# A change to a kernel

A Trainium2 kernel in raw Bass. Each change is traced through the code before it is run; then its result is given, and at the end why.

## The inputs

From the reference program:

~~~python
D_MODEL = 1024
BATCH = 1
SEQ = 128
DEPTH = 2
DEC_BATCH = 1
DEC_SEQ = 512
PAST_LEN = 128
GRID_W = 64
H_A = 4
D_A = 64
H_B = 4
D_B = 128
CONV_K = 5
CHUNK = 64
H_C = 4
D_C = 128
WIN_R = 8
WIN_C = 16
N_EXPERTS = 16
D_EXPERT = 1024
EC_FACTOR = 2
Q_BLOCK = 128
ROPE_BASE = 10000.0
EPS = 1e-6
NEG = -1e30
W_A = H_A * 2 * D_A
W_B = H_B * D_B
W_C = H_C * D_C
SPLIT_SIZES = (W_A, W_A, W_A,
               W_B, W_B, W_B, W_B,
               2 * H_B, 2 * H_B,
               W_C, W_C, W_C,
               D_MODEL, D_MODEL, D_MODEL)
D_IN = 3 * W_A + 4 * W_B + 4 * H_B + 3 * W_C + 3 * D_MODEL
kernel_name = 'hybrid_diffusion_prefix_trunk_step'
_drawn_inputs = setup_inputs
def setup_inputs(seed: int = 0) -> dict:
    key = jax.random.key(seed)
    keys = iter(jax.random.split(key, 40))
    def nrm(shape, scale):
        return jax.random.normal(next(keys), shape, jnp.float32) * scale
    D = D_MODEL
    dt = jnp.exp(jax.random.uniform(next(keys), (DEPTH, 2, H_B), jnp.float32, math.log(1e-3), math.log(1e-1)))
    return {
        'x_prompt': nrm((BATCH, SEQ, D), 1.0),
        'x_sample': nrm((DEC_BATCH, DEC_SEQ, D), 1.0),
        'c': nrm((DEC_BATCH, D), 1.0),
        'cache_diff_k': nrm((DEC_BATCH, DEPTH, PAST_LEN, H_A, 2 * D_A), 1.0),
        'cache_diff_v': nrm((DEC_BATCH, DEPTH, PAST_LEN, H_A, 2 * D_A), 1.0),
        'cache_na_k': nrm((DEC_BATCH, DEPTH, PAST_LEN, H_C, D_C), 1.0),
        'cache_na_v': nrm((DEC_BATCH, DEPTH, PAST_LEN, H_C, D_C), 1.0),
        'state_delta': nrm((DEC_BATCH, DEPTH, 2, H_B, D_B, D_B), 0.1),
        'c_ctx': nrm((D,), 1.0),
        'w_ada': nrm((DEPTH, D, 6 * D), 0.5 * D ** -0.5),
        'b_ada': nrm((DEPTH, 6 * D), 0.02),
        'g_norm1': 1.0 + nrm((DEPTH, D), 0.02),
        'g_norm2': 1.0 + nrm((DEPTH, D), 0.02),
        'w_in': nrm((DEPTH, D, D_IN), D ** -0.5),
        'conv_w': nrm((DEPTH, CONV_K, 3 * W_B), CONV_K ** -0.5),
        'a_log': jnp.log(jax.random.uniform(next(keys), (DEPTH, 2, H_B), jnp.float32, 1.0, 16.0)),
        'dt_bias': jnp.log(jnp.expm1(dt)),
        'g_onorm': 1.0 + nrm((DEPTH, D_B), 0.02),
        'lam_qk': nrm((DEPTH, 4, D_A), 0.1),
        'g_subln': 1.0 + nrm((DEPTH, 2 * D_A), 0.02),
        'rpb': nrm((DEPTH, H_C, 2 * WIN_R - 1, 2 * WIN_C - 1), 0.1),
        'w_br_a': nrm((DEPTH, W_A, D), W_A ** -0.5),
        'w_br_b': nrm((DEPTH, W_B, D), W_B ** -0.5),
        'w_br_c': nrm((DEPTH, W_C, D), W_C ** -0.5),
        'w_out': nrm((DEPTH, D, D), D ** -0.5),
        'w_router': nrm((DEPTH, D, N_EXPERTS), D ** -0.5),
        'w_e_gate': nrm((DEPTH, N_EXPERTS, D, D_EXPERT), D ** -0.5),
        'w_e_up': nrm((DEPTH, N_EXPERTS, D, D_EXPERT), D ** -0.5),
        'w_e_down': nrm((DEPTH, N_EXPERTS, D_EXPERT, D), D_EXPERT ** -0.5),
        'g_final': 1.0 + nrm((D,), 0.02),
    }
def setup_inputs(seed=0):
    import zlib
    import numpy as np
    out = dict(_drawn_inputs(seed))
    spreads = {}
    factors = {'cache_na_k': 3.719,
     'cache_na_v': 3.182,
     'state_delta': 3.342,
     'g_norm2': 6.615,
     'g_onorm': 8.0,
     'g_subln': 8.0,
     'rpb': 64.0,
     'g_final': 8.555}
    for name, (base, spread) in spreads.items():
        noise = np.random.default_rng([zlib.crc32(name.encode()), seed]).standard_normal(out[name].shape)
        drawn = base * np.exp(spread * noise) if base else spread * noise
        out[name] = __import__('jax').numpy.asarray(drawn.astype(out[name].dtype))
    for name, factor in factors.items():
        out[name] = (out[name] * factor).astype(out[name].dtype)
    return out
~~~

## The kernel

This version passes the check below. Parts that the changes do not touch are left out, as marked.

~~~python
import math
from contextlib import ExitStack
import numpy as np
import concourse.bass as bass
from concourse import mybir
F32 = mybir.dt.float32
U32 = mybir.dt.uint32
ALU = mybir.AluOpType
ACT = mybir.ActivationFunctionType
AX = mybir.AxisListType.X
P = 128
D = 1024
# ... lines 13 to 15 left out
T = TS + TP
NT = T // P
NTS = TS // P
H = 4
BR = H * P
# ... lines 21 to 131 left out
for _n, _w in [("ident", P), ("eps", 1), ("fold", NE), ("tri", 2 * P), ("strict", 2 * P), ("eye32", 32), ("n32", P),
# ... lines 133 to 136 left out
def constants():
# ... lines 138 to 142 left out
    put("ident", np.eye(P))
# ... lines 144 to 148 left out
    for qt in (0, 1, NTS - 1):
        col = qt * COLS + np.arange(P)[:, None] % COLS
        cs = np.clip(col - WIN_C // 2, 0, GRID_W - WIN_C)
        w = qt * COLS - COLS // 2 + np.arange(WINK)[None, :]
# ... lines 153 to 234 left out
AUNITS = [(-1, NTS)] + [(h, qt) for h in range(H) for qt in range(NTS)]
NA = len(AUNITS)
# ... lines 237 to 256 left out
def build(nc, A, O):
    with ExitStack() as ctx:
        sig = Signals(nc, ctx)
        def sb(name, words):
            return ctx.enter_context(nc.sbuf_tensor(name, [P, words], F32))
# ... lines 262 to 283 left out
        ident = C("ident")
# ... lines 285 to 317 left out
        aV = at(12800, (NT, BR))
# ... lines 319 to 321 left out
        cval = [at(15872 + 1024 * i, (H, P)) for i in range(2)]
# ... lines 323 to 325 left out
        combx = [at(21504 + 512 * i, (NTS, P)) for i in range(2)]
        aT = at(22528, (NT, TS))
        bmt = [at(o, (4, GROWS * WINK)) for o in (25088, 15360)]
        ktp = at(26112, (BR,))
        rot = xflat[:, 512 * (NSTAGE + 1):512 * (NSTAGE + 1) + TS]
        osq = at(23552, (P,))
        sq1, rt1 = at(19968, (H, T)), at(22528, (H, T))
        merged = at(7680, (KD, T))
        lstage = [[xflat[:, 512 * j:512 * j + 512] for j in range(5)], [at(10240 + 512 * j, (512,)) for j in range(5)]]
        gsig = [xflat[:, 0:4 * T].rearrange("p (k t) -> p k t", k=4)] + [at((17408, 12800)[i % 2], (4, T)) for i in range(5)]
        brs, brsp = at(15360, (2, TS)), at(16384, (H, TP))
        xtmp, xtmpp = at(0, (2, TS)), at(2 * TS, (2, H, TP))
        sqp = at(13056, (KD, TP))
        wr2 = at(14080, (2 * KD * NE + NE,))
        wsh, wsum = at(2048, (KD, 2, NE)), at(2304, (2, NE))
        XE = [at(20992 + KD * (SLS + SLOTP) * i, (KD, SLS + SLOTP)) for i in range(2)]
        picked = [at(22528 + D * i, (D,)) for i in range(NROWS)]
        h2tok = at(15872, (NT, D))
        ring += [at(3072, (4096,)), at(15872, (4096,)), xflat[:, 0:4096]]
        aff = at(25600, (NT, NE))
        affs = at(25680, (NT, NE))
        affK, affT = at(26240, (T,)), at(14464, (T,))
        best, slot = at(25760, (SL + 16,)), at(25856, (SL + 16,))
        gsam, gpro = at(25952, (NE,)), at(25968, (NE,))
        hid, hidp = at(12288, (512,)), at(12800, (256,))
        hidT, hidTp = at(13056, (4, 2, SLS)), at(13568, (2, 4, SLOTP))
        Y = [at(D * i, (D,)) for i in range(NROWS)]
        ysum = [at(3072 + D * t + 1024 * (t == NTS), (D,)) for t in range(NT)]
        iota, onehot = at(9856, (T,)), at(9216, (T,))
        gates, gatep = at(15104, (512,)), at(15616, (256,))
        xrow = hT.rearrange("p k t -> p (k t)").rearrange("p (t d) -> p t d", t=NT)
        frow = at(10496, (D,))
        ysq = at(NS, (D,))
        cond = at(5120, (2, KD))
        ps = [ctx.enter_context(nc.psum_tensor(f"unit{i}", [P, 512], F32)) for i in range(2)]
        work = ctx.enter_context(nc.psum_tensor("work", [P, 6 * 512], F32))
        W = [work[:, 512 * i:512 * i + 512] for i in range(6)]
        SCORED = [(work[:, 1536 * i:1536 * i + T], work[:, 1536 * i + 2 * TS - TP:1536 * i + 3 * TS]) for i in range(2)]
        MAIN, CTX = (slice(0, TS), slice(TP, T)), (slice(TS, T), slice(0, TP))
        RPW = WINK + COLS
        scr = nc.dram_tensor("rpb_scratch", [DEPTH, H * (2 * WIN_R - 1), COLS * RPW], F32).ap()
        spill = nc.dram_tensor("spill", [DEPTH, len(SPILLED) + len(LATE), P, H * T], F32).ap()
        h2rows = [nc.dram_tensor(f"h2_rows{l}", [T, D], F32).ap() for l in range(DEPTH)]
        moesum = [nc.dram_tensor(f"moe_sum{l}", [T, D], F32).ap() for l in range(DEPTH)]
        gscr = nc.dram_tensor("decay_sums", [DEPTH, 2 * NT * H * P], F32).ap()
        nscr = nc.dram_tensor("delta_lower", [DEPTH, 2 * NT, 2, P, H * P], F32).ap()
        xspill = nc.dram_tensor("x_spill", [DEPTH, P, KD * T], F32).ap()
        rpt = vrow[0:H * (2 * WIN_R - 1), 0:RPW]
        def h4(ap):
            return ap[:, :].rearrange("p (h c) -> p h c", h=H)
        def tile_t(t):
            return slice(t * P, (t + 1) * P)
        def block_rows(a, s):
            b = 3 - s if a else s
            return slice(NB * b, NB * b + NB)
        def columns(ap, a):
            v = ap.rearrange("p (b a c) -> p a b c", b=NTS, a=2)
            if a < NTS - 1:
                at0 = COLS // 2 + COLS * a
                return [(slice(0, P), v[:, :, :, at0:at0 + COLS])]
# ... lines 386 to 391 stand in the diff
        nega = sc[:, 0:8]
        gg, beta, gt1, gt2 = [sc[:, 8 + 40 * i:48 + 40 * i] for i in range(4)]
        gsum = sc[:, 256:336]
        gcum, glast, eg, egl, kds, bk1 = [sc[:, 256 + 40 * i:296 + 40 * i] for i in range(6)]
        bk2, bexp = gt2, gt1
        ssk, ssq = sc[:, 168:188], sc[:, 496:516]
        rk = sc[:, 200:220]
        def by_tile(x):
            return x.rearrange("p (d t h) -> p t d h", d=2, t=NT)
        def both(x):
            return x.unsqueeze(1).to_broadcast([P, 2, NT * H])
        def of(x, d, t):
            return x[:, 20 * d + 4 * t:20 * d + 4 * t + 4]
        lamc = sc[:, 188:189]
        lam4 = sc[:, 189:193]
        mx, nm, rs, cf = [[stat[:, 16 * i + a:16 * i + b] for i in range(2)] for a, b in ((0, 4), (4, 6), (6, 10), (10, 12))]
        mxp, nmp, rsp, cfp = [stat[:, 32 + 8 * i:40 + 8 * i] for i in range(4)]
        orms = sc[:, 220:240]
        sof = sc[:, 240:245]
        rstd = sc[:, 245:250]
        slotu = ctx.enter_context(nc.sbuf_tensor("slotu", [P, SL + NE], U32))
        rank, token = slotu[0:NE, 0:SL], slotu[0:SL, SL:SL + NE]
        first_prompt = slotu[0:SLP, 0:1]
        block = ctx.enter_context(nc.Block())
        @block.sync
        def _(sp):
            def slot_free(c):
                l, q = c // LAYER_CHUNKS, c % LAYER_CHUNKS
                s = slot_of(c)[0]
                if q < PRE_CHUNKS + MRING and s == 3:
                    sp.wait_ge(sig["unit_computed"], unit_no(l, "wo"))
                elif q < PRE_CHUNKS + MRING and s == 4:
# ... lines 424 to 435 left out
            for l in range(DEPTH):
# ... lines 437 to 477 left out
                def store_late(i):
                    to = spill[l, len(SPILLED) + i].rearrange("p (h t) -> p h t", h=H)
                    for j in range(5):
                        sp.wait_ge(sig["late_emptied"], 5 * (2 * l + i) + j + 1)
# ... lines 482 to 501 left out
                back(flat(aV), "va", 0, "v_loaded")
                load_plan(last + 3)
                sp.wait_ge(sig["v_loaded"], 16 * (11 * l + 1))
                sp.dma_start(O["new_diff_v"][0, l].rearrange("t h d -> t (h d)"), aV[:, NTS, :])\
# ... lines 506 to 516 left out
                sp.dma_start(aV[:, NTS, :], rows[NTS]).then_inc(sig["prompt_v_loaded"], 16)
                for a in range(NTS - 1):
                    for odd in range(2):
                        col = GRID_W * odd + COLS // 2 + COLS * a
                        sp.dma_start(aV[64 * odd:64 * odd + 64, a, :], rows[0:NTS, col:col + COLS, :])\
                            .then_inc(sig["v_loaded"], 16)
                for side in range(2):
                    for odd in range(2):
                        col = GRID_W * odd + side * (GRID_W - COLS // 2)
                        p0 = 64 * side + 32 * odd
                        sp.dma_start(aV[p0:p0 + 32, NTS - 1, :], rows[0:NTS, col:col + COLS // 2, :])\
                            .then_inc(sig["v_loaded"], 16)
                sp.wait_ge(sig["prompt_v_loaded"], 16 * (l + 1))
                sp.dma_start(O["new_na_v"][0, l].rearrange("t h d -> t (h d)"), aV[:, NTS, :])\
# ... lines 531 to 557 left out
        def _(pool):
# ... lines 559 to 561 left out
            for l in range(DEPTH):
# ... lines 563 to 639 left out
                for i, (kk, vv) in enumerate((("cache_diff_k", "cache_diff_v"), ("cache_na_k", "cache_na_v"))):
# ... lines 641 to 643 left out
                    pool.dma_start(cval[i], A[vv][0, l]).then_inc(sig[f"cache{i}_loaded"], 16)
# ... lines 645 to 656 left out
                def mask_bias(h):
# ... lines 658 to 662 left out
                    if h >= 2:
                        pool.wait_ge(sig["maxima_ready"], NA * (2 * l + 1) + 1 + NTS * (h - 1))
# ... lines 665 to 732 left out
        def _(pe):
            mm = nc.tensor.matmul
            tr = nc.tensor.transpose
            unit = [0]
            def begin(n):
                if n >= 2:
                    pe.wait_ge(sig["unit_emptied"], n - 1)
                return ps[n % 2]
# ... lines 741 to 746 left out
            def project(l, name, i, src, kk=KD, wait=None, after=None):
                c = chunk_no(l, name, i)
                w = chunk_in(c)
                bank = begin(unit_no(l, name, i))
                for m in range(4):
                    for k in range(kk):
                        if wait and m == 0:
                            pe.wait_ge(*wait(k))
                        last = mm(bank[:, tile_t(m)], w[:, k, m * P:(m + 1) * P], src[:, k, TS:T],
# ... lines 756 to 759 left out
                for m in range(4):
                    bank = begin(unit_no(l, name, i, 1 + m))
                    for k in range(kk):
                        if wait and m == 0:
                            pe.wait_ge(*wait(KD + k))
                        last = mm(bank[:, :], w[:, k, m * P:(m + 1) * P], src[:, k, 0:TS],
# ... lines 766 to 791 left out
            def fill_rows(l, name, i):
                w = chunk_in(chunk_no(l, name, i))
                bank = begin(unit_no(l, name, i))
                for m in range(4):
                    for k in range(KD):
                        last = mm(bank[:, tile_t(m)], w[:, k, m * P:(m + 1) * P], hT[:, k, TS:T],
# ... lines 798 to 802 left out
                for m in range(4):
                    bank = begin(unit_no(l, name, i, 1 + m))
                    for k in range(KD):
                        last = mm(bank[:, :], w[:, k, m * P:(m + 1) * P], hT[:, k, 0:TS],
# ... lines 807 to 819 left out
            def late_units(l, i):
                for j in range(5):
                    n = 5 * (2 * l + i) + j
                    w = chunk_in(chunk_no(l, *LATE[i]))
                    if n:
                        pe.wait_ge(sig["late_emptied"], n)
                    for s in range(KD):
                        if j == 0:
                            for k in range(4 * (s % 2), 4 * (s % 2) + 4):
                                m = s // 2
                                last = mm(ps[1][:, tile_t(m)], w[:, k, m * P:(m + 1) * P], hT[:, k, TS:T],
                                          start=k == 0, stop=k == KD - 1)
                        else:
                            last = mm(ps[1][:, :], w[:, s, (j - 1) * P:j * P], hT[:, s, 0:TS],
# ... lines 834 to 860 left out
            def router_rows(g, bank, cols, k0):
                for k in range(k0, k0 + 4):
                    at0 = KD * NE * g + NE * k
                    last = mm(bank[32 * (k - k0):32 * (k - k0) + 32, 0:cols.stop - cols.start], wr2[:, at0:at0 + 32],
# ... lines 865 to 872 left out
            for l in range(DEPTH):
# ... lines 874 to 877 left out
                def turn_delta(t):
# ... lines 879 to 883 left out
                    for i in range(3):
                        for h in range(H):
                            last = tr(W[(2, 0, 1)[i]][:, tile_t(h)], cT[i][:, h, tile_t(t)], ident)
                    last.then_inc(sig["kv_turned"], 1)
                def beside_gate(j):
# ... lines 889 to 901 left out
                    if j == 3:
                        pe.wait_ge(sig["gsum_copied"], l + 1)
                        tr(W[4][0:2 * NT * H, 256:256 + P], gcum, ident).then_inc(sig["gsum_computed"], 1)
# ... lines 905 to 917 left out
                def turn_keys(br):
                    pe.wait_ge(sig[f"cache{br}_loaded"], 32 * (l + 1))
                    for h in range(H):
                        tr(W[4][:, tile_t(h)], ctok[br][:, h, :], ident)
                    pe.wait_ge(sig["k_loaded"], 16 * (2 * l + br + 1))
                    for h in range(H):
                        last = tr(W[5][:, tile_t(h)], K[br][:, h, TS:T], ident)
# ... lines 925 to 991 left out
                for h in range(H):
# ... lines 993 to 995 left out
                    for t in range(NTS):
                        tr(W[b][:, tile_t(t)], otok[:, t, tile_t(h)], ident)
                    tr(W[b + 1][:, 0:TP], otok[:, NTS, tile_t(h)], ident).then_inc(sig["o_turned"], 1)
# ... lines 999 to 1004 left out
                def branch(br):
                    nb = 2 * l + br
# ... lines 1007 to 1009 left out
                    def scores(i):
                        h, qt = AUNITS[i]
                        s = W[3 * (i % 2):3 * (i % 2) + 3]
                        if br and i == 0:
                            pe.wait_ge(sig["q_loaded"], 16 * (nb + 1))
                            pe.wait_ge(sig["cache_copied"], nb + 1)
                            pe.wait_ge(sig["exps_ready"], NA * nb)
                        if i >= 2:
                            pe.wait_ge(sig["exps_ready"], NA * nb + i - 1)
                        if h < 0:
                            for g in range(H):
                                for c in range(comps):
                                    rows = slice(c * kd, (c + 1) * kd)
                                    last = mm(s[2 * c][:, tile_t(g)], aQ[rows, g, TS:T], aK[rows, g, TS:T],
                                              start=True, stop=True)
                        elif br:
                            q = aQ[:, h, tile_t(qt)]
                            mm(s[0][:, 2 * P:3 * P], q, ckT[:, h, :], start=True, stop=True)
                            for u in range(2):
                                for at_, k in columns(aK[:, h, 0:TS], (qt + u - 1) % NTS):
                                    last = mm(s[0][:, P * u + at_.start:P * u + at_.stop], q, k, start=True, stop=True)
                        else:
                            q = [aQ[c * kd:(c + 1) * kd, h, tile_t(qt)] for c in range(comps)]
                            k = [aK[c * kd:(c + 1) * kd, h, 0:TS] for c in range(comps)]
                            kx = [ckT[c * kd:(c + 1) * kd, h, :] for c in range(comps)]
                            mm(s[1][:, 0:P], q[0], kx[0], start=True, stop=True).then_inc(sig["ctx_scored"], 1)
                            mm(s[0][:, :], q[0], k[0], start=True, stop=True)
                            mm(s[2][:, :], q[1], k[1], start=True, stop=True)
                            pe.wait_ge(sig["ctx_scored"], H * NTS * l + i)
                            last = mm(s[1][:, TS - P:TS], q[1], kx[1], start=True, stop=True)
                        last.then_inc(sig["scores_computed"], 1)
                    def turn(i):
                        h, qt = AUNITS[i]
                        n = NA * nb + i
                        pe.wait_ge(sig["probs_ready"], n + 1)
                        if i:
                            pe.wait_ge(sig["probs_copied"], n)
# ... lines 1047 to 1057 stand in the diff
                                pe.wait_ge(sig["prompt_v_loaded"], 16 * (l + 1))
                            else:
                                pe.wait_ge(sig["v_loaded"], 16 * (11 * l + 1))
                            pe.wait_ge(sig["late_emptied"], 5 * nb + 1)
                            pe.wait_ge(sig["probs_copied"], NA * nb + 1)
                            for g in range(H):
                                last = mm(ps[1][:, tile_t(g)], aV[:, NTS, tile_t(g)], aT[:, NTS, tile_t(g)],
# ... lines 1065 to 1075 stand in the diff
                                        qt = (a + 1 - u) % NTS
# ... lines 1077 to 1088 stand in the diff
                scores(0)
                pe.wait_ge(sig["new_k_copied"], 2 * l + 1)
                scores(1)
                for br in range(2):
                    nb = 2 * l + br
                    extra = late_units(l, br)
                    if br == 0:
                        pe.wait_ge(sig["unit_emptied"], unit_no(l, "br" + BRANCHES[0]))
                    for i in range(NA):
                        if i == 0:
                            for _ in range(KD):
                                next(extra)
# ... lines 1101 to 1106 stand in the diff
                                pe.wait_ge(sig["attn_out"], NPV * nb + AUNITS[i][0] + 1)
# ... lines 1108 to 1120 stand in the diff
                    for h in range(H):
                        pe.wait_ge(sig["tile_squared"], (H + 2) * l + h + 1)
                        mm(W[h][:, :], ones[:, :], sq1[:, h, 0:TS], start=True, stop=True)
                        last = mm(W[4][:, tile_t(h)], ones[:, :], sq1[:, h, TS:T], start=True, stop=True)
                    last.then_inc(sig["sub_summed"], 1)
                for s in BRANCHES:
                    for half in range(2):
                        if s == "a" and half == 0:
                            pe.wait_ge(sig["sub_scaled"], H * (l + 1))
                        first = s == BRANCHES[0] and half == 0
                        if first:
                            pe.wait_ge(sig["probs_copied"], NA * (2 * l + 2))
                        project(l, "br" + s, half, dict(a=oaT, b=obT, c=ocT)[s], kk=H,
                                after=(lambda j: weigh(H - 1) if j == 0 else None) if first else None)
                        if s == BRANCHES[0] and half == 0:
                            sub_sums()
                wo = []
                for u in range(KD):
                    half, m = u // 4, u % 4
                    if m == 0:
                        wo.append(chunk_in(chunk_no(l, "wo", half)))
                    bank = begin(wo_unit(l, half, m))
                    for k in range(KD):
                        if u == 0 and k in (0, 4, 5, 6, 7):
                            pe.wait_ge(sig["merged_ready"], 30 * l + (25 if k == 0 else 23 + k))
                        last = mm(bank[:, :], wo[half][:, k, m * P:(m + 1) * P], merged[:, k, 0:TS],
                                  start=k == 0, stop=k == KD - 1)
                    used(last)
                    if u == 4:
                        pe.wait_ge(sig["mod2_ready"], 2 * l + 2)
                        mm(W[0][:, 96:96 + 2 * NE], ones[:, :], wsum.rearrange("p g e -> p (g e)"), start=True, stop=True)
                        pe.wait_ge(sig["x_added"], XADDS * l + 4)
                        router_rows(0, W[2], slice(0, TS), 0)
                def wo_prompt(half, m):
                    bank = begin(wo_unit(l, half, None))
                    for k in range(KD):
                        last = mm(bank[:, tile_t(m)], wo[half][:, k, m * P:(m + 1) * P], merged[:, k, TS:T],
# ... lines 1158 to 1164 left out
                def turn_x(first, last_, banks, src):
                    for n in range(first, last_):
# ... lines 1167 to 1169 left out
                        for k in range(4):
                            last = tr(banks[half][:, tile_t(k)], src[:, 4 * half + k, tile_t(t)], ident)
# ... lines 1172 to 1186 left out
                for t in range(NTS):
                    last = tr(W[1][0:NE, tile_t(t)], aff[:, t, :], ident)
# ... lines 1189 to 1195 left out
                for half in range(2):
# ... lines 1197 to 1203 left out
                    if half == 0:
                        pe.wait_ge(sig["unit_emptied"], wo_unit(l, 1, None) + 1)
                        for c in range(2):
                            for k in range(4):
                                mm(ps[0][SLS * c:SLS * c + SLS, tile_t(k)],
                                   mod[:, 40 + 4 * c + k, 0:1].to_broadcast([P, SLS]), ident, start=True, stop=True)
                        for c in range(4):
                            for k in range(2):
                                spread = mm(ps[1][SLOTP * c:SLOTP * c + SLOTP, tile_t(k)],
                                          mod[:, 40 + 2 * c + k, 1:2].to_broadcast([P, SLOTP]), ident, start=True, stop=True)
# ... lines 1214 to 1218 left out
                tr(W[3][0:SLS, P:P + NE], slot[0:NE, 0:SLS], ident[0:NE, 0:NE]).then_inc(sig["slot_turned"], 1)
                turn_x(8, 2 * NT, W[4:6], xT)
                pe.wait_ge(sig["aff_ready"], 2 * l + 2)
                tr(W[3][0:NE, 2 * P:3 * P], aff[:, NTS, :], ident).then_inc(sig["aff_turned"], 1)
                pe.wait_ge(sig["gates_ready"], l + 1)
                turn_x(2 * NT, 2 * NT + 4, (W[4], ps[1]), xT)
                pe.wait_ge(sig["slots_ready"], 5 * l + 3)
                mm(W[3][SLS:SLS + SLOTP, P:P + NE], slot[0:NE, SLS:SLS + SLOTP], ident[0:NE, 0:NE], start=True, stop=True)\
                    .then_inc(sig["slot_turned"], 1)
                mm(W[3][0:SLOTP, P + NE:P + 2 * NE], slot[0:NE, SLS:SLS + SLOTP], ident[0:NE, 0:NE], start=True, stop=True)\
                    .then_inc(sig["slot_turned"], 1)
                for c in range(2):
                    mm(W[2][SLS * c:SLS * c + SLS, 0:NE], best[0:NE, 0:SLS], ident[0:NE, 0:NE], start=True, stop=True)
                for c in range(4):
                    last = mm(W[5][SLOTP * c:SLOTP * c + SLOTP, 0:NE], best[0:NE, SLS:SLS + SLOTP],
                              ident[0:NE, 0:NE], start=True, stop=True)
                last.then_inc(sig["slot_turned"], 1)
                def turn_first(r):
                    n = SLS + SLOTP
                    for k in range(KD):
                        last = tr(W[k // 4][:, n * (k % 4) + r.start:n * (k % 4) + r.stop], picked[0][r, tile_t(k)], ident[r, r])
                    return last
                def turn_rows(e):
# ... lines 1242 to 1244 left out
                    for k in range(KD):
                        last = tr(W[k // 4][:, n * (k % 4):n * (k % 4) + n], picked[b][0:n, tile_t(k)], ident[0:n, 0:n])
                    last.then_inc(sig["rows_turned"], 1)
                def expert_chunk(e, part, runs=None):
# ... lines 1249 to 1252 left out
                    big, low = dict(g=(ps[0], W[3]), u=(ps[1], W[4]), d=(W[2], W[5]))[kind]
# ... lines 1254 to 1287 left out
                def turn_hidden(e):
# ... lines 1289 to 1291 left out
                    for m in range(4):
                        tr(W[0][:, tile_t(m)], hid[:, tile_t(m)], ident)
                    for m in range(2):
                        last = tr(W[1][:, tile_t(m)], hidp[:, tile_t(m)], ident)
# ... lines 1296 to 1298 left out
                turn_x(2 * NT + 4, 2 * NT + 6, (W[4], ps[1]), xT)
                expert_chunk(0, "g0", (True,))
                turn_x(2 * NT + 6, 2 * NT + 8, (W[4], ps[1]), xT)
# ... lines 1302 to 1304 left out
                turn_x(2 * NT + 8, 4 * NT, (W[4], ps[1]), xT)
# ... lines 1306 to 1330 left out
                for half in range(2):
                    for k in range(4):
                        mm(W[3 + half][:, tile_t(k)], ysum[NTS][:, tile_t(4 * half + k)], ident, start=True, stop=False)
# ... lines 1334 to 1336 left out
                for k in range(KD):
# ... lines 1338 to 1340 left out
                    for t in range(NTS):
                        last = mm(W[2 + 2 * (k % 2)][:, tile_t(t)], ysum[t][:, tile_t(k)], ident,
# ... lines 1343 to 1361 left out
        def _(act):
# ... lines 1363 to 1368 left out
            def unit(n):
                act.wait_ge(sig["unit_computed"], n + 1)
                return ps[n % 2]
            def emptied(ins):
                ins.then_inc(sig["unit_emptied"], 1)
            def copy_context(n, dst, f=ACT.Copy):
                emptied(a_(dst, h4(unit(n)), f))
            def copy_unit(n, dst, f=ACT.Copy, scale=1.0):
                emptied(a_(dst, unit(n)[:, :], f, scale=scale))
            def ada(l, a):
                act.wait_ge(sig["ada_computed"], ada_no(l, a) + 1)
                if a % 4 == 3:
                    a_(adarow[a >= 4], W[1 if l and a < 4 else 5][:, :], ACT.Copy).then_inc(sig["mod_ready"], 1)
            def fold(l, a):
                act.wait_ge(sig["ada_computed"], ada_no(l, a) + 2)
                a_(mod[:, 4 * a - 12:4 * a + 4, :].rearrange("p (j m) g -> p j m g", m=4),
                   W[5][:, 0:32].rearrange("p (m j g) -> p j m g", m=4, j=4), ACT.Copy).then_inc(sig["mod_ready"], 1)
# ... lines 1386 to 1420 left out
            for l in range(DEPTH):
                shift(l, 0)
                def drain(gap):
                    for name, i, j in DRAINS[gap]:
# ... lines 1425 to 1438 left out
                        if name == "qc" and j:
                            n_ = unit_no(l, name, i, j)
                            emptied(a_(stage[n % NSTAGE].rearrange("p (q r c) -> p r q c", q=NTS, r=GROWS),
                                       unit(n_)[:, :].rearrange("p (r q c) -> p r q c", q=NTS, r=GROWS), ACT.Copy))
# ... lines 1443 to 1459 left out
                a_(abrow[:, 0:TS], W[2][:, :], ACT.Copy)
                a_(abrow[:, TS:T], W[3][:, 0:TP], ACT.Copy).then_inc(sig["ab_copied"], 1)
                copy_context(unit_no(l, "zb"), obT[:, :, TS:T], ACT.Silu)
                conv_silu(11)
                def keep_keys(t):
                    act.wait_ge(sig["kv_turned"], NT * l + t + 1)
                    ch.mark(a_(ktok[:, t, :], W[0][:, :], ACT.Copy))
# ... lines 1467 to 1479 left out
                for h in range(H):
                    copy_unit(unit_no(l, "zb", 0, 1 + h), obT[:, h, 0:TS], ACT.Silu)
                    if h == 2:
                        act.wait_ge(sig["gsum_computed"], 2 * l + 2)
                        a_(gcT, W[4][0:2 * NT * H, 256:256 + P], ACT.Copy).then_inc(sig["sums_turned"], 1)
# ... lines 1485 to 1512 left out
                for p in range(NG // 2):
                    n = NG // 2 * l + p
                    drain((p, 0))
                    for a in range(2):
                        act.wait_ge(sig["s_computed"], 6 * n + 5 + a)
                        a_(gZT[a], h4(W[(4, 2)[a]]), ACT.Copy).then_inc(sig["z_copied"], 1)
# ... lines 1519 to 1532 left out
                def copy_keys(br):
                    nb = 2 * l + br
                    act.wait_ge(sig["keys_turned"], nb + 1)
                    a_(ckT, h4(W[4]), ACT.Copy).then_inc(sig["cache_copied"], 1)
                    if nb:
                        act.wait_ge(sig["new_k_stored"], 16 * nb)
                    a_(ktp, W[5][:, :], ACT.Copy).then_inc(sig["new_k_copied"], 1)
# ... lines 1540 to 1550 left out
                act.wait_ge(sig["token_sums"], 4 * l + 4)
                a_(lam4[:, 2:4], lam4[:, 0:2], ACT.Exp).then_inc(sig["layer_rooted"], 1)
                for br in range(2):
                    nb = 2 * l + br
                    def exps(i):
                        h, qt = AUNITS[i]
                        n, p = NA * nb + i, i % 2
                        s = W[3 * p:3 * p + 3]
                        act.wait_ge(sig["maxima_ready"], n + 1)
                        if i >= 2:
                            act.wait_ge(sig["probs_ready"], n - 1)
                        if h < 0:
                            for g in range(H):
                                for c in range(2 - br):
                                    j = 2 * g + c
                                    last = a_(prob[p][:, c, tile_t(g)], s[2 * c][:, tile_t(g)], ACT.Exp,
                                              bias=nmp[:, j:j + 1], scale=1.0 if br == 0 else P ** -0.5,
                                              accum_out=rsp[:, j:j + 1])
                        elif br == 0:
                            for c in range(2):
                                last = a_(prob[p][:, c, :], SCORED[p][c], ACT.Exp, bias=nm[p][:, c:c + 1],
                                          accum_out=rs[p][:, c:c + 1])
                        else:
                            near = prob[p][:, 0, 0:3 * P]
                            last = a_(near, near, ACT.Exp, bias=nm[p][:, 0:1], accum_out=rs[p][:, 0:1])
                        last.then_inc(sig["exps_ready"], 1)
                    def copy_probs(i):
                        h, qt = AUNITS[i]
                        act.wait_ge(sig["probs_turned"], NA * nb + i + 1)
                        if h < 0:
                            a_(aT[:, NTS, :], ps[0][:, :], ACT.Copy).then_inc(sig["probs_copied"], 1)
                            return
                        if qt == 0:
# ... lines 1584 to 1592 stand in the diff
                        if h < 0:
                            a_(out[:, :, TS:T], h4(ps[1]), ACT.Copy).then_inc(sig["attn_out"], 1)
                        elif br:
                            a_(out[:, h, 0:TS].rearrange("p (r q c) -> p q r c", r=GROWS, q=NTS),
                               weighed(h).rearrange("p (q r c) -> p q r c", r=GROWS, q=NTS), ACT.Copy)\
                                .then_inc(sig["attn_out"], 1)
                        else:
                            a_(out[:, h, 0:TS], weighed(h), ACT.Copy).then_inc(sig["attn_out"], 1)
                    def copy_late(j):
                        act.wait_ge(sig["late_computed"], 5 * nb + j + 1)
                        a_(lstage[br][j], ps[1][:, :], ACT.Copy).then_inc(sig["late_emptied"], 1)
                    exps(0)
                    exps(1)
                    if br:
                        act.wait_ge(sig["late_stored"], 16 * (5 * nb))
                    else:
                        for d in range(NSTAGE):
                            act.wait_ge(sig[f"stage{d}_stored"], 16 * (l + 1) * STAGED[d])
                        act.wait_ge(sig["rotated_stored"], 16 * (l + 1) * len(ROTATED))
                    for i in range(NA):
# ... lines 1613 to 1626 stand in the diff
                act.wait_ge(sig["attn_out"], 2 * NPV * (l + 1))
                act.wait_ge(sig["new_v_stored"], 32 * (l + 1))
                act.wait_ge(sig["new_k_stored"], 32 * (l + 1))
                act.wait_ge(sig["probs_turned"], 2 * NA * (l + 1))
                for h in range(H):
                    a_(sq1[:, h, :], oaT[:, h, :], ACT.Square).then_inc(sig["tile_squared"], 1)
                for b, s in enumerate(BRANCHES):
                    for half in range(2):
                        g = 2 * b + half
                        if g:
                            act.wait_ge(sig["merged_ready"], 5 * (6 * l + g - 1) + 1)
                        copy_context(unit_no(l, "br" + s, half), brsp)
                        act.wait_ge(sig[f"gate{half}_loaded"], 16 * (3 * l + b + 1))
                        a_(gsig[g], gsig[g], ACT.Sigmoid).then_inc(sig["gate_ready"], 1)
                        for m in range(4):
                            if g or m >= 2:
                                act.wait_ge(sig["merged_ready"], 5 * (6 * l + g) + (m if m >= 2 else m - 1))
                            copy_unit(unit_no(l, "br" + s, half, 1 + m), brs[:, m % 2, :])
                            if g == 1 and m == 1:
                                act.wait_ge(sig["sub_summed"], l + 1)
                                for h in range(H):
                                    a_(rt1[:, h, 0:TS], W[h][:, :], ACT.Sqrt, bias=eps, scale=1.0 / P)
                                a_(rt1[:, :, TS:T], h4(W[4]), ACT.Sqrt, bias=eps, scale=1.0 / P)\
                                    .then_inc(sig["layer_rooted"], 1)
                act.wait_ge(sig["mod2_ready"], 2 * l + 1)
                def switch_to(function):
                    a_(stat[:, 95:96], eps, function)
                switch_to(ACT.Sqrt)
                for u in range(KD):
                    emptied(a_(xtmp[:, u % 2, :], unit(wo_unit(l, u // 4, u % 4))[:, :], ACT.Copy,
                               scale=mod[:, 16 + u, 0:1]))
                    act.wait_ge(sig["x_added"], XADDS * l + u + 1)
                    square(2 * l + 1, u, TS)
                def route(i, tiles, cols, bank, sums):
                    act.wait_ge(sig["logits_rowed"], 2 * l + i + 1)
                    a_(affT[:, cols], bank[:, 0:cols.stop - cols.start], ACT.Copy).then_inc(sig["logits_copied"], 1)
# ... lines 1663 to 1668 left out
                def gate_prompt(half):
                    bank = unit(wo_unit(l, half, None))
                    for k in range(4):
                        last = a_(xtmpp[:, half, k, :], bank[:, tile_t(k)], ACT.Copy, scale=mod[:, 16 + 4 * half + k, 1:2])
                    emptied(last)
                def keep_h(first, last_):
                    for n in range(first, last_):
                        t, half = n // 2, n % 2
                        act.wait_ge(sig["x_turned"], 4 * NT * l + n + 1)
                        a_(h2tok[:, t, 512 * half:512 * half + 512], W[4 + half][:, :], ACT.Copy, scale=rstd[:, t:t + 1])\
# ... lines 1679 to 1683 left out
                def keep_x(first, last_):
                    for n in range(first, last_):
                        t, half = n // 2 - NT, n % 2
                        act.wait_ge(sig["x_turned"], 4 * NT * l + n + 1)
                        a_(xrow[:, t, 512 * half:512 * half + 512], (W[4], ps[1])[half][:, :], ACT.Copy)\
# ... lines 1689 to 1710 left out
                a_(gates, ps[0][:, :], ACT.Copy)
                a_(gatep, ps[1][:, 0:256], ACT.Copy).then_inc(sig["gates_ready"], 1)
                keep_h(8, 10)
                keep_x(2 * NT, 4 * NT)
                def gate_hidden(e):
# ... lines 1716 to 1718 left out
                    a_(hid, ps[0][:, :], ACT.Silu)
                    a_(hidp, W[3][:, 0:256], ACT.Silu).then_inc(sig["hid_gated"], 1)
                def copy_turned(e):
                    act.wait_ge(sig["hid_turned"], l * NE + e + 1)
                    a_(hidT, W[0][:, :].rearrange("p (m h s) -> p m h s", m=4, h=2), ACT.Copy)
                    a_(hidTp, W[1][:, 0:256].rearrange("p (m q s) -> p m q s", m=2, q=4), ACT.Copy)\
# ... lines 1725 to 1742 left out
        def _(dve):
# ... lines 1744 to 1776 left out
            for l in range(DEPTH):
# ... lines 1778 to 1993 left out
                for br in range(2):
                    nb = 2 * l + br
# ... lines 1996 to 2005 left out
                    def maxima(i):
                        h, qt = AUNITS[i]
                        n, p = NA * nb + i, i % 2
# ... lines 2009 to 2022 left out
                        else:
# ... lines 2024 to 2027 left out
                            ch.mark(STT(near[:, 0:2 * P], s[0][:, 0:2 * P], P ** -0.5, bmt[h % 2][:, TAIL[qt], :],
# ... lines 2029 to 2032 left out
                    def combine(i):
                        h, qt = AUNITS[i]
                        n, p = NA * nb + i, i % 2
# ... lines 2036 to 2038 left out
                        if h >= 2 and qt == 0:
                            dve.wait_ge(sig["ctx_turned"], H * nb + h - 1)
# ... lines 2041 to 2054 left out
                        x = combx[h % 2][:, qt, :]
# ... lines 2056 to 2068 left out
                    for i in range(NA):
                        combine(i)
                        if i + 2 < NA:
# ... lines 2072 to 2166 left out
                def gate_up(e):
                    dve.wait_ge(sig["moe_computed"], moe_no(l, e, "u1") + 1)
                    dve.wait_ge(sig["hid_gated"], l * NE + e + 1)
                    TT(hid, ps[1][:, :], hid, ALU.mult)
# ... lines 2171 to 2238 left out
            for t in range(NT):
                for half, bank in enumerate(last_banks(t)):
                    dve.wait_ge(sig["sum_turned"], (KD + 2) * (DEPTH - 1) + 2 * t + half + 1)
                    x = ysum[t][:, 512 * half:512 * half + 512]
                    last = TT(x, bank[:, :], x, ALU.add)
# ... lines 2244 to 2283 left out
~~~

## The check

Each version is built for the chip and then run in the instruction-level simulator with its race detector on. The run must end, and the outputs must be finite and agree with the reference within bounds. A version can fail by a data race, a semaphore race, a deadlock, NaN or inf, wrong values, a read of memory that it has not written, or a refusal by the build. The simulator fills memory that was never written with NaN and refuses most reads of bytes that still belong to an earlier tile.

## Change 1, to the kernel above

~~~diff
--- before.py
+++ after.py
@@ -386,6 +386,8 @@
             return [(slice(0, P // 2), v[:, :, :, 0:COLS // 2]), (slice(P // 2, P), v[:, :, :, GRID_W - COLS // 2:GRID_W])]
         def weighed(h):
             return W[1] if h == H - 1 else ps[1][:, :]
+        def context(br, h):
+            return W[2] if br or h == H - 1 else ps[0][:, :]
         def last_banks(t):
             return ((W[0], W[1]), (W[3], W[4]), (W[2], W[5]))[t % 3]
         GRP = ((0, slice(0, TS)), (1, slice(TS, T)))
@@ -1047,11 +1049,12 @@
                         for kt in range(2 if br and h >= 0 else NTS):
                             last = tr(ps[0][:, tile_t(kt)], comb[i % 2][:, tile_t(kt)], ident)
                         last.then_inc(sig["probs_turned"], 1)
-                        if qt == NTS - 1:
-                            pe.wait_ge(sig["late_emptied"], 5 * nb + h + 2)
-                            for t in range(NTS):
-                                last = tr(ps[1][:, tile_t(t)], combx[h % 2][:, t, :], ident)
-                            last.then_inc(sig["ctx_turned"], 1)
+                    def turn_context(h):
+                        if br == 0 and h < H - 1:
+                            pe.wait_ge(sig["probs_copied"], NA * nb + 1 + NTS * (h + 1))
+                        for t in range(NTS):
+                            last = tr(context(br, h)[:, tile_t(t)], combx[h % 2][:, t, :], ident)
+                        last.then_inc(sig["ctx_turned"], 1)
                     def weigh(h):
                         if h < 0:
                             if br:
@@ -1065,11 +1068,12 @@
                                           start=True, stop=True)
                         else:
                             pe.wait_ge(sig["probs_copied"], NA * nb + 1 + NTS * (h + 1))
-                            pe.wait_ge(sig["ctx_copied"], H * nb + h + 1)
+                            pe.wait_ge(sig["late_emptied"], 5 * nb + h + 2)
                             bank = weighed(h)
                             if br and h == 0:
                                 pe.wait_ge(sig["v_loaded"], 16 * 11 * (l + 1))
                             if br:
+                                pe.wait_ge(sig["ctx_copied"], H * nb + h + 1)
                                 mm(bank, cval[br][:, h, :], aT[:, NTS, :], start=True, stop=False)
                                 for a in range(NTS):
                                     for u in (1, 0):
@@ -1077,12 +1081,13 @@
                                         last = mm(bank[:, tile_t(qt)], aV[:, a, tile_t(h)], aT[:, u, tile_t(qt)],
                                                   start=False, stop=a == NTS - 1 and u == 0)
                             else:
-                                for kt in range(NT):
-                                    v = aV[:, kt, tile_t(h)] if kt < NTS else cval[br][:, h, :]
-                                    last = mm(bank, v, aT[:, kt, :], start=kt == 0, stop=kt == NT - 1)
+                                for kt in range(NTS):
+                                    mm(bank, aV[:, kt, tile_t(h)], aT[:, kt, :], start=kt == 0, stop=False)
+                                pe.wait_ge(sig["ctx_copied"], H * nb + h + 1)
+                                last = mm(bank, cval[br][:, h, :], aT[:, NTS, :], start=False, stop=True)
                         last.then_inc(sig["pv_computed"], 1)
-                    return scores, turn, weigh
-                scores, turn, weigh = branch(0)
+                    return scores, turn, turn_context, weigh
+                scores, turn, turn_context, weigh = branch(0)
                 pe.wait_ge(sig["delta_turned"], H * (l + 1))
                 pe.wait_ge(sig["q_loaded"], 16 * (2 * l + 1))
                 pe.wait_ge(sig["cache_copied"], 2 * l + 1)
@@ -1101,6 +1106,8 @@
                         if i + 2 < NA:
                             scores(i + 2)
                         if i and AUNITS[i - 1][1] >= NTS - 1:
+                            if br == 0 and i > 1:
+                                turn_context(AUNITS[i - 1][0])
                             weigh(AUNITS[i - 1][0])
                         if i and AUNITS[i][1] in (1, 2):
                             if AUNITS[i][1] == 1:
@@ -1108,13 +1115,16 @@
                             for _ in range(KD // 2):
                                 next(extra)
                         turn(i)
+                        if br and AUNITS[i][1] == NTS - 1:
+                            turn_context(AUNITS[i][0])
                         if br == 0 and i == NA - 2:
                             pe.wait_ge(sig["exps_ready"], NA * nb + NA - 1)
                             turn_keys(1)
                     if br == 0:
-                        weigh_last = weigh
-                        scores, turn, weigh = branch(1)
+                        turn_last, weigh_last = turn_context, weigh
+                        scores, turn, turn_context, weigh = branch(1)
                         scores(0)
+                        turn_last(H - 1)
                         weigh_last(H - 1)
                         scores(1)
                 def sub_sums():
@@ -1584,9 +1594,9 @@
                             act.wait_ge(sig["pv_computed"], NPV * nb + 1 + h)
                         n = 2 if br else NTS
                         a_(aT[:, 0:n, tile_t(qt)], h4(ps[0])[:, 0:n], ACT.Copy).then_inc(sig["probs_copied"], 1)
-                        if qt == NTS - 1:
-                            act.wait_ge(sig["ctx_turned"], H * nb + h + 1)
-                            a_(aT[:, NTS, :], ps[1][:, :], ACT.Copy).then_inc(sig["ctx_copied"], 1)
+                    def copy_context_probs(h):
+                        act.wait_ge(sig["ctx_turned"], H * nb + h + 1)
+                        a_(aT[:, NTS, :], context(br, h), ACT.Copy).then_inc(sig["ctx_copied"], 1)
                     def copy_out(h):
                         act.wait_ge(sig["pv_computed"], NPV * nb + h + 2)
                         out = oaT if br == 0 else ocT
@@ -1613,14 +1623,20 @@
                         if i == 0:
                             copy_late(0)
                         if i and AUNITS[i - 1][1] >= NTS - 1:
+                            if br == 0 and i > 1:
+                                copy_context_probs(AUNITS[i - 1][0])
                             copy_out(AUNITS[i - 1][0])
                         copy_probs(i)
+                        if br and AUNITS[i][1] == NTS - 1:
+                            copy_context_probs(AUNITS[i][0])
                         if br == 0 and i == NA - 2:
                             copy_keys(1)
                         if i + 2 < NA:
                             exps(i + 2)
                         if i and AUNITS[i][1] == 2:
                             copy_late(1 + AUNITS[i][0])
+                    if br == 0:
+                        copy_context_probs(H - 1)
                     copy_out(H - 1)
                     if br == 0:
                         store_keys(1)
~~~

### Trace

1. Hunks in order.
 - New helper `context(br, h)`: `W[2]` if `br or h == H - 1`, else `ps[0]`.
 - PE `turn`: the block for qt == NTS-1 goes (wait on `late_emptied`, four transposes of `combx` into `ps[1]`, `ctx_turned`). A new `turn_context(h)` targets `context(br, h)`; for br 0 and h < 3 it first waits on `probs_copied`.
 - `weigh`: a `late_emptied` wait replaces the early `ctx_copied` wait. `ctx_copied` moves before the `cval` matmul, which for br 0 is the fifth.
 - `branch` returns four functions.
 - PE loop: br 0 calls `turn_context` just before `weigh` (i > 1); br 1 calls it after `turn(i)` at qt 3; `turn_last(H - 1)` sits between branch 1's `scores(0)` and `weigh_last`.
 - ACT: the context copy becomes `copy_context_probs(h)`, called at mirrored places.

2. Unit numbers: NTS = 4, H = 4, NA = 17, unit i = 1 + 4h + qt, unit 0 is (-1, 4). `AUNITS[i - 1][1] >= 3` holds at i = 1, 5, 9, 13. At i = 1, `i > 1` excludes the context, as `weigh(-1)` needs none. At 5, 9, 13 the heads are 0, 1, 2; head 3 of br 0 is handled by `turn_last`. Br 1 calls at i = 4, 8, 12, 16. Each branch gives four increments of `ctx_turned` and of `ctx_copied`, in head order, so `H * nb + h + 1` stays exact.

3. br 0, h = 0: does `turn_context(0)` overwrite `ps[0]` while ACT reads unit 4? It waits `probs_copied >= NA*nb + 1 + 4`, and `copy_probs(4)` is the fifth increment of the branch. For h = 2 the value is 13, unit 12. Exact.

4. Next write of `ps[0]`: `turn(5)` waits `probs_copied >= NA*nb + 5`, already true before the context copy. But `weigh(0)` stands between on PE, and waits `ctx_copied >= H*nb + 1` before its last matmul. PE passes that wait only after ACT has read `ps[0]`. Closed by that line.

5. Progress for br 0 at i = 5. PE: `scores(7)` waits `exps_ready` at 6, which ACT's `exps(5)` gave in its trip 3. `turn_context(0)` needs `copy_probs(4)`, ACT trip 4. `weigh(0)` needs `late_emptied` at 2: `copy_late(1)` in ACT trip 3. ACT trip 5 runs `copy_context_probs(0)`, `copy_out(0)`, `copy_probs(5)`; PE gives `ctx_turned`, `pv_computed`, `probs_turned` in the same order. ACT's `exps(6)` in trip 4 needs maxima of scores issued in PE trip 4. No cycle. Trips 9 and 13 shift by four.

6. DVE reuse of `combx`: `combine(9)` (h = 2) waits `ctx_turned >= H*nb + 1`, now given at PE trip 5; `combine(13)` waits 2, given at trip 9. PE trip 9 needs only copies through unit 8, so DVE at unit 13 blocks nobody it depends on.

7. Across branches: `turn_last(3)` reads `combx[1]` after `scores(0)` of br 1. Can DVE write `combx[1]` for br 1, h = 1 (unit 5) too early? That unit needs scores issued after `scores(1)`, itself after `turn_last` on PE, and the Trainium skill says MATMULs complete in program order. `combx[0]` for unit 1 needs `scores(1)` also. The data read were complete by the `probs_ready` wait of `turn(16)`.

8. Is `W[2]` free for `turn_last(3)`? Unit 16 of br 0 is even and uses W[0:3]. Before br 1's `scores(0)`, PE waits `exps_ready >= NA * nb` = 17, so `exps(16)` has read both SCORED ranges, with the maxima before it. Br 1's `scores(0)` writes `s[2 * c]`; the ACT side loops `range(2 - br)`, one component, so only `W[0]` is used. The line defining `comps` is left out; a second component would collide, but the ACT loop and one `q` per head say one. `weigh_last(3)` writes `W[1]`, while ACT reads `W[2]`: different banks. DVE maxima of br 1 read `s[0]`, `W[0]` or `W[3]`.

9. Progress here: ACT after trip 16 runs `copy_context_probs(3)`, waiting `ctx_turned` 4. PE first passes `scores(0)`: `exps_ready` 17 came in ACT trip 14, `cache_copied` in trip 15. The `q_loaded` producer is left out, but `weigh_last` already stood after that wait, so the same ACT `copy_out(3)` depended on it. No printed line makes that load need `ctx_turned`.

10. `W[2]` in br 1. `turn_context(h)` has no wait of its own. At i = 4, `turn(4)` waited `probs_copied >= 17 + 4`, whose last increment is `copy_probs(3)` of br 1, later on strict-FIFO ACT than br 0's copy of context 3. At i = 8, `turn(8)` waited for `copy_probs(7)`, after `copy_context_probs(0)`, which follows `copy_probs(4)`. At 16, likewise for context 2. Br 1 scores touch only `s[0]`, so `W[2]` has no other writer.

11. `aT[:, NTS, :]`: ACT overwrites it at context h; the last reader is `weigh(h - 1)`. `copy_probs` at qt 0 waits `pv_computed >= NPV*nb + 1 + h`, earlier on ACT. Br 1's unit 0 write follows `copy_out(3)` of br 0, which waited for `weigh_last`. Readers in `weigh` have `ctx_copied` directly before the `cval` matmul, br 1 included.

12. The removed `late_emptied` wait: `ps[1]` is no longer written by contexts; `weigh(h)` writes it after `late_emptied >= 5nb + h + 2`, which covers late unit h + 1. Br 1, h = 3 now waits inside `project`, after unit j = 0. Could `project` first overwrite `ps[1]` before `copy_late(4)` has read it? The pre-wait `probs_copied >= NA*(2l+2)` needs `copy_probs(16)`; `copy_late(4)` is in ACT trip 15, earlier. Late units still wait `attn_out` before reusing `ps[1]`.

13. The split accumulation in br 0: kt 0 has start, kt 1..3 neither, the fifth stop only; nothing else writes that bank between, so the flag scope in the skill's PSUM page is undisturbed. Operands match the old ones.

14. After br 1, `sub_sums` writes `W[2]` after `tile_squared`, whose squares follow the context copy on ACT. `sq1` (19968 to 22528) covers `combx`; ACT had waited for `ctx_turned` and `attn_out` before squaring.

15. Types: `W[2]` and `ps[0][:, :]` are both P by 512 fp32 and sliceable; `turn_last` keeps branch 0's own `br` and `nb`.

16. The riskiest new access is the context in `ps[0]` before `turn(i)`, closed by `ctx_copied` inside `weigh`; next is `W[2]` beside br 1's first scores, closed by `exps_ready >= NA * nb`. No fault appears in the printed lines; the forecast is a pass, with residual risk in the omitted `comps` and load waits.

Verdict before the run: it passes the check (chance of passing: 88 in 100).

### Result

The version passed the check. It also gave the right result on a Trainium2 chip.

## Why change 1 passed

A near version failed with a data race:

~~~text
PsumBankConflict: PSUM bank conflict (core 0): PE WRITE(work) and the earlier Activation READ(work) both use PSUM bank 6, partitions 0-31, and nothing orders them: the earlier instruction is Activation instruction #267 and engine PE is only synchronized with Activation instructions through #265.
Prior Instruction I-15258 : ACT Activation out=[dt.float32@arena_set+19840:[[26880, 128], [1, 640]], dt.float32@stat_set+23:[[96, 128], [1, 1]]] in=[dt.float32@work_set+2432:[[3072, 128], [1, 640]], dt.float32@stat_set+21:[[96, 128], [1, 1]], 1, 0] func=ActivationFunctionType.Exp  update:S[exps_ready]++1
[cut]
~~~

From that version to this one (the hunks that bear on the fault; 3 others are left out):

~~~diff
--- before.py
+++ after.py
@@ -362,5 +362,4 @@
         W = [work[:, 512 * i:512 * i + 512] for i in range(6)]
         SCORED = [(work[:, 1536 * i:1536 * i + T], work[:, 1536 * i + 2 * TS - TP:1536 * i + 3 * TS]) for i in range(2)]
-        TURNED = work[:, :].rearrange("p (a x) -> p a x", a=2)[:, :, T:T + 2 * P]
         MAIN, CTX = (slice(0, TS), slice(TP, T)), (slice(TS, T), slice(0, TP))
         RPW = WINK + COLS
@@ -388,4 +387,6 @@
         def weighed(h):
             return W[1] if h == H - 1 else ps[1][:, :]
+        def context(br, h):
+            return W[2] if br or h == H - 1 else ps[0][:, :]
         def last_banks(t):
             return ((W[0], W[1]), (W[3], W[4]), (W[2], W[5]))[t % 3]
@@ -1049,8 +1050,10 @@
                             last = tr(ps[0][:, tile_t(kt)], comb[i % 2][:, tile_t(kt)], ident)
                         last.then_inc(sig["probs_turned"], 1)
-                        if qt == NTS - 1:
-                            for t in range(NTS):
-                                last = tr(TURNED[:, t // 2, tile_t(t % 2)], combx[h % 2][:, t, :], ident)
-                            last.then_inc(sig["ctx_turned"], 1)
+                    def turn_context(h):
+                        if br == 0 and h < H - 1:
+                            pe.wait_ge(sig["probs_copied"], NA * nb + 1 + NTS * (h + 1))
+                        for t in range(NTS):
+                            last = tr(context(br, h)[:, tile_t(t)], combx[h % 2][:, t, :], ident)
+                        last.then_inc(sig["ctx_turned"], 1)
                     def weigh(h):
                         if h < 0:
@@ -1103,4 +1107,6 @@
                             scores(i + 2)
                         if i and AUNITS[i - 1][1] >= NTS - 1:
+                            if br == 0 and i > 1:
+                                turn_context(AUNITS[i - 1][0])
                             weigh(AUNITS[i - 1][0])
                         if i and AUNITS[i][1] in (1, 2):
@@ -1110,11 +1116,14 @@
                                 next(extra)
                         turn(i)
+                        if br and AUNITS[i][1] == NTS - 1:
+                            turn_context(AUNITS[i][0])
                         if br == 0 and i == NA - 2:
                             pe.wait_ge(sig["exps_ready"], NA * nb + NA - 1)
                             turn_keys(1)
                     if br == 0:
-                        weigh_last = weigh
-                        scores, turn, weigh = branch(1)
+                        turn_last, weigh_last = turn_context, weigh
+                        scores, turn, turn_context, weigh = branch(1)
                         scores(0)
+                        turn_last(H - 1)
                         weigh_last(H - 1)
                         scores(1)
@@ -1586,8 +1595,7 @@
                         n = 2 if br else NTS
                         a_(aT[:, 0:n, tile_t(qt)], h4(ps[0])[:, 0:n], ACT.Copy).then_inc(sig["probs_copied"], 1)
-                        if qt == NTS - 1:
-                            act.wait_ge(sig["ctx_turned"], H * nb + h + 1)
-                            a_(aT[:, NTS, :].rearrange("p (a x) -> p a x", a=2), TURNED, ACT.Copy)\
-                                .then_inc(sig["ctx_copied"], 1)
+                    def copy_context_probs(h):
+                        act.wait_ge(sig["ctx_turned"], H * nb + h + 1)
+                        a_(aT[:, NTS, :], context(br, h), ACT.Copy).then_inc(sig["ctx_copied"], 1)
                     def copy_out(h):
                         act.wait_ge(sig["pv_computed"], NPV * nb + h + 2)
@@ -1616,6 +1624,10 @@
                             copy_late(0)
                         if i and AUNITS[i - 1][1] >= NTS - 1:
+                            if br == 0 and i > 1:
+                                copy_context_probs(AUNITS[i - 1][0])
                             copy_out(AUNITS[i - 1][0])
                         copy_probs(i)
+                        if br and AUNITS[i][1] == NTS - 1:
+                            copy_context_probs(AUNITS[i][0])
                         if br == 0 and i == NA - 2:
                             copy_keys(1)
@@ -1624,4 +1636,6 @@
                         if i and AUNITS[i][1] == 2:
                             copy_late(1 + AUNITS[i][0])
+                    if br == 0:
+                        copy_context_probs(H - 1)
                     copy_out(H - 1)
                     if br == 0:
~~~

The riskiest choice is where each head's context transposes land beside ACT's `Exp` reads.

In the near version, `turn(i)` at qt == NTS - 1 wrote them to `TURNED`, words 640 to 896 and 2176 to 2432 of `work`. The second range lies in `W[4]`, PSUM bank 6. The blamed ACT read starts at `work` word 2432 and takes 640 words. That is `SCORED[1][1]`, an odd unit of br 0, and its first 128 words share `W[4]`. The words are disjoint but the bank is the same. The turned units are 4, 8, 12 and 16, all even, so the pair is likely `turn(i)` against `exps(i + 1)`. `turn(i)` waits for its own unit's probabilities and, through `probs_copied`, for `copy_probs(i - 1)`, which ACT issues before `exps(i + 1)`; neither wait covers that read.

The deciding rule is the PSUM skill page's: two engines must be ordered per bank and quadrant, whatever the address. The message agrees.

Here `context` gives br 0 heads 0 to 2 `ps[0]`, guarded by `pe.wait_ge(sig["probs_copied"], NA * nb + 1 + NTS * (h + 1))`, with `ctx_copied` inside `weigh` before the next `turn`. The last head of br 0 takes `W[2]` after `exps_ready` reaches `NA * nb`. In br 1 nothing else uses `W[2]`. The kernel before the change used `ps[1]`, outside the score banks. The near version on a chip: not run.

The trace in hindsight. The forecast was right. Steps 3, 4, 8 and 10 decided it: they show `ps[0]` and `W[2]` free of readers at each context write. Recounted: `probs_copied` 5 is unit 4 and 13 is unit 12, `exps(16)` is issued in ACT trip 14, and 17 + 4 = 21 is `copy_probs(3)` of br 1. Step 8 rested on the left-out `comps` line and step 9 on the left-out `q_loaded` producer. The passing run shows that neither causes a failure. The trace did not ask why the contexts avoid the score banks `W[3]` to `W[5]`, which is where the near version broke.

To carry over. When a transpose target moves within PSUM, list by 2 KiB bank every other engine's read of that bank, including the next unit's score reads, and find the wait that orders each one; disjoint words in one bank do not separate two engines.
